# A change to a kernel

A Trainium2 kernel in raw Bass. Each change is traced through the code before it is run; then its result is given, and at the end why.

## The inputs

From the reference program:

~~~python
D_MODEL = 2048
BATCH = 1
SEQ = 256
DEPTH = 1
HEAD_DIM = 128
D_MIX = D_MODEL
N_MIX_HEADS = D_MIX // HEAD_DIM
RET_HEADS = N_MIX_HEADS // 4
GDN_HEADS = (N_MIX_HEADS - RET_HEADS) // 2
MOBA_HEADS = N_MIX_HEADS - RET_HEADS - GDN_HEADS
RET_W = RET_HEADS * HEAD_DIM
GDN_W = GDN_HEADS * HEAD_DIM
MOBA_W = MOBA_HEADS * HEAD_DIM
IN_WIDTH = 4 * RET_W + 4 * GDN_W + 2 * GDN_HEADS + 4 * MOBA_W
RET_CHUNK = 128
GDN_CHUNK = 64
GDN_CONV = 4
MOBA_BLOCK = 256
MOBA_TOP_K = 3
MOBA_Q_BLOCK = 64
RMS_EPS = 1e-6
kernel_name = 'hymba_style_retention_gdn_moba_block'
_drawn_inputs = setup_inputs
def setup_inputs(seed: int = 0) -> dict:
    key = jax.random.key(seed)
    ks = jax.random.split(key, 12)
    f32 = jnp.float32
    x = jax.random.normal(ks[0], (BATCH, SEQ, D_MODEL), f32)
    norm_w = 1.0 + 0.02 * jax.random.normal(ks[1], (DEPTH, D_MODEL), f32)
    w_in = jax.random.normal(ks[2], (DEPTH, D_MODEL, IN_WIDTH), f32) * D_MODEL ** -0.5
    conv_w = jax.random.normal(ks[3], (DEPTH, GDN_CONV, 3 * GDN_W), f32) * GDN_CONV ** -0.5
    a_log = jnp.log(jax.random.uniform(ks[4], (DEPTH, GDN_HEADS), f32, minval=1.0, maxval=16.0))
    dt = jnp.exp(jax.random.uniform(ks[5], (DEPTH, GDN_HEADS), f32,
                                    minval=math.log(1e-3), maxval=math.log(0.1)))
    dt_bias = dt + jnp.log(-jnp.expm1(-dt))
    ret_norm_w = 1.0 + 0.02 * jax.random.normal(ks[6], (DEPTH, RET_HEADS, HEAD_DIM), f32)
    gdn_norm_w = 1.0 + 0.02 * jax.random.normal(ks[7], (DEPTH, HEAD_DIM), f32)
    q_norm_w = 1.0 + 0.02 * jax.random.normal(ks[8], (DEPTH, HEAD_DIM), f32)
    k_norm_w = 1.0 + 0.02 * jax.random.normal(ks[9], (DEPTH, HEAD_DIM), f32)
    w_out = jax.random.normal(ks[10], (DEPTH, D_MIX, D_MODEL), f32) * D_MIX ** -0.5
    return {'x': x, 'norm_w': norm_w, 'w_in': w_in, 'conv_w': conv_w, 'a_log': a_log,
            'dt_bias': dt_bias, 'ret_norm_w': ret_norm_w, 'gdn_norm_w': gdn_norm_w,
            'q_norm_w': q_norm_w, 'k_norm_w': k_norm_w, 'w_out': w_out}
def setup_inputs(seed=0):
    import zlib
    import numpy as np
    out = dict(_drawn_inputs(seed))
    spreads = {}
    factors = {'norm_w': 3.392, 'ret_norm_w': 8.0, 'gdn_norm_w': 8.0, 'q_norm_w': 8.0, 'k_norm_w': 8.0}
    for name, (base, spread) in spreads.items():
        noise = np.random.default_rng([zlib.crc32(name.encode()), seed]).standard_normal(out[name].shape)
        drawn = base * np.exp(spread * noise) if base else spread * noise
        out[name] = jnp.asarray(drawn.astype(out[name].dtype))
    for name, factor in factors.items():
        out[name] = (out[name] * factor).astype(out[name].dtype)
    return out
~~~

## The kernel

This version passes the check below. Parts that the changes do not touch are left out, as marked.

~~~python
from contextlib import ExitStack
import numpy as np
import concourse.bass as bass
from concourse import mybir
F32 = mybir.dt.float32
F32R = mybir.dt.float32r
ALU = mybir.AluOpType
ACT = mybir.ActivationFunctionType
AX = mybir.AxisListType
P = 128
D = 2048
T = 256
C = T // P
KC = D // P
RET, GDN, MOBA = 4, 6, 6
RET_COL = 0
GDN_COL = 4 * RET * P
AB_COL = GDN_COL + 4 * GDN * P
MOBA_COL = AB_COL + 2 * GDN
AB = 2 * GDN
EPS = 1e-6
SCALE = float(P) ** -0.5
CONV = 4
PAD = CONV - 1
TK = 2
TPH = KC // TK
UPT = 4 * TK
HEADS = RET + GDN + MOBA
# ... lines 29 to 35 stand in the diff
LEVELS = 7
HALF = P // 2
HALVES = [(0, 0), (2, HALF), (1, 0), (3, HALF), (0, HALF), (2, 0), (1, HALF), (3, 0)]
K_ID, K_UP, K_ONE = 0, P, 2 * P
K_POW = 3 * P
K_FIRST = K_POW + 8
K_LEVEL = K_FIRST
K_DECAY = K_LEVEL + (LEVELS - 2) * HALF
K_DIST = K_DECAY + RET * P
K_FIRST_T = K_DIST + 3 * P
K_STACK = K_FIRST_T + HALF
K_KDEC = K_STACK + HALF
K_QDEC = K_KDEC + RET
K_COLS = K_QDEC + RET
R_NORM = 0
R_CONV = R_NORM + KC
R_RET = R_CONV + CONV * 3 * GDN
R_GDN = R_RET + RET
R_Q = R_GDN + 1
R_K = R_Q + 1
R_ROWS = R_K + 1
START = -10
U_GDN = {"gram": START, "ktr": 16, "vtok": 40, "t5": 64, "x6": 68, "y6": 72, "v0": 76, "s1": 81, "ks": 85, "v1": 90, "o": 95,
         "tr": 113}
for _l in range(1, LEVELS - 1):
    U_GDN[f"x{_l}"] = 12 * _l - 4
# ... lines 62 to 68 stand in the diff
    t = np.zeros((P, K_COLS), np.float64)
    p, c = np.arange(P)[:, None], np.arange(P)[None, :]
    t[:, K_ID:K_ID + P] = p == c
    t[:, K_UP:K_UP + P] = p <= c
    t[:, K_ONE:K_ONE + P] = 1
    c2 = np.arange(HALF)[None, :]
    for l in range(1, LEVELS - 1):
        b = 2 ** l
        t[:, K_LEVEL + (l - 1) * HALF:K_LEVEL + l * HALF] = ((p // b) % 2 == 1) & (c2 // b == p % HALF // b - 1)
    for h in range(RET):
        lg = np.log1p(-2.0 ** (-5.0 - h))
        t[:, K_DECAY + h * P:K_DECAY + (h + 1) * P] = np.where(c >= p, np.exp(np.maximum(c - p, 0) * lg), 0) * SCALE
# ... lines 81 to 89 left out
def layer(nc, x, norm_w, w_in, conv_w, a_log, dt_bias, ret_norm_w, gdn_norm_w, q_norm_w, k_norm_w, w_out,
          table, out):
    ctx = ExitStack()
    with ctx:
# ... lines 94 to 96 left out
        def S(name):
            if name not in sems:
                sems[name] = ctx.enter_context(nc.semaphore(name))
            return sems[name]
# ... lines 101 to 135 left out
        ab = sb("ab", [P, 16, C, GDN])
        wab_hi = sb("wab_hi", [P, KC, AB], F32R)
        wab_lo = sb("wab_lo", [P, KC, AB], F32R)
        bias = sb("bias", [P, 2, GDN])
# ... lines 140 to 186 left out
        def wait_used(eng, n):
# ... lines 188 to 190 left out
            elif g < HEADS and (g == 0 or q % 2):
                eng.wait_ge(S("proj_done"), 4 * g + q // 2 + 1)
            elif g < HEADS:
                eng.wait_ge(S("tile_used"), TPH - 1 + (g - 1) * TPH // 2 + q // 2 + 1)
            elif q < TPH - 1:
# ... lines 196 to 214 left out
        def _(sp):
# ... lines 216 to 218 left out
            def load(n):
# ... lines 220 to 223 left out
                elif n >= NRAW // 2:
                    sp.wait_ge(S("hT_psum"), 8)
                dst = w_raw[:, n % NRAW, :].rearrange("p (k n) -> p k n", k=TK)
                if group < HEADS:
                    kind, j = PAIRS[group // 2]
                    heads = {"gdn": GDN, "ret": RET, "moba": MOBA}[kind]
                    col = {"gdn": GDN_COL, "ret": RET_COL, "moba": MOBA_COL}[kind]
# ... lines 231 to 255 left out
            for n in range(TILES):
# ... lines 257 to 268 left out
                if n == NRAW - 1:
                    sp.dma_start(bias[:, 0, :], a_log[0:1, :].broadcast_to([P, GDN])).then_inc(S("bias_in"), 16)
                    sp.dma_start(bias[:, 1, :], dt_bias[0:1, :].broadcast_to([P, GDN])).then_inc(S("bias_in"), 16)
# ... lines 272 to 275 left out
        def _(act):
# ... lines 277 to 288 left out
            def first_tap(g, s):
                p, h = g // 2, g % 2
                j = PAIRS[p][1]
                act.wait_ge(S("evac"), 4 * g + s + 1)
                if j and s < 2:
                    act.wait_ge(S("silu_kq"), 4 * (j - 1) + 2 * h + 2)
                elif j:
                    act.wait_ge(S("silu_v"), j)
                act.activation(conv_at(h, {0: 1, 1: 0, 2: 2}[s]), raw[:, h, s, 0:T], ACT.Copy,
                               scale=pcol[:, R_CONV + s * GDN + 2 * j + h:][:, 0:1]).then_inc(S("tap"), 1)
            def send(n):
                g, c = n // 2, n % 2
                act.wait_ge(S("out_ready"), n + 1)
                act.dma_start(out[0, c * P:(c + 1) * P, g * 512:(g + 1) * 512],
                              sq[:, n % 2].rearrange("p c k t -> p (c k t)")).then_inc(S(f"out_sent{n % 2}"), 16)
            pos = [0]
            def advance(u):
                for v in range(pos[0], min(u, 64 * GROUPS)):
                    if finished(v):
# ... lines 308 to 314 stand in the diff
                    if v > 64 * HEADS and v % 64 == 0:
                        send(2 * (v // 64 - HEADS) - 2)
                        send(2 * (v // 64 - HEADS) - 1)
                pos[0] = max(pos[0], u)
            act.wait_ge(S("x0_in"), 16)
            act.activation(junk_a,
                           x_sb[:, 0, 0:1024], ACT.Square, accum_out=sm[:, 0:1]).then_inc(S("ss_act"), 1)
            act.wait_ge(S("x1_in"), 16)
            act.wait_ge(S("ss_act"), 1)
            act.activation(junk_a, x_sb[:, 1, 0:1024], ACT.Square, accum_out=sm[:, 2:3]).then_inc(S("ss_act"), 1)
            high_part(0)
            for k in range(KC):
# ... lines 327 to 337 left out
            act.activation(sm[:, 16:16 + GDN], bias[:, 0, :], ACT.Exp).then_inc(S("expa_done"), 1)
# ... lines 339 to 346 left out
            act.activation(ab[:, A_TB], mx[1][:, 0:2 * AB].rearrange("p (c h) -> p c h", c=C)[:, :, GDN:], ACT.Tanh,
# ... lines 348 to 364 left out
            def decay_exp(j):
                act.wait_ge(S("clip_done"), 4 * (j + 1))
                act.activation(ee[:, :, :], dd[:, :, :], ACT.Exp).then_inc(S("exp_decay"), 1)
            th3, cv3 = (b[:, :].rearrange("p (h s t) -> p h s t", h=2, s=3) for b in (th, cv))
            def tanh_kq(j, h):
                act.wait_ge(S("conv_kq"), 2 * j + h + 1)
                act.activation(th3[:, h, 0:2], cv3[:, h, 0:2], ACT.Tanh, scale=0.5).then_inc(S("tanh_kq"), 1)
            def square_first(j):
                act.wait_ge(S("silu_kq"), 4 * j + 2)
                act.activation(sq[:, 0], kq[:, 0], ACT.Square).then_inc(S("sq"), 1)
            def square_second(j):
                for i in range(2):
                    act.wait_ge(S("silu_kq"), 4 * j + 3 + i)
# ... lines 378 to 384 stand in the diff
                act.wait_ge(S("ktr"), j + 1)
                act.activation(ktok[:, :, :], mx[3][:, 0:2 * P].rearrange("p (h c) -> p h c", h=2), ACT.Copy).then_inc(S("ktok"), 1)
                act.wait_ge(S("conv_v"), 2 * j + 2)
                act.activation(th3[:, :, 2], cv3[:, :, 2], ACT.Tanh, scale=0.5).then_inc(S("tanh_v"), 1)
                advance(U["vtok"] + 2)
                act.wait_ge(S("vtok"), j + 1)
                act.wait_ge(S("g_scalars"), j + 1)
# ... lines 392 to 400 stand in the diff
                act.wait_ge(S("gs"), 6 * (j + 1))
                act.wait_ge(S("gtr"), j + 1)
# ... lines 403 to 410 stand in the diff
                    act.activation(v0[:, h, :], mx[3][:, h * P:(h + 1) * P], ACT.Copy,
                                   scale=sm[:, 124 + 2 * h:125 + 2 * h]).then_inc(S("v0"), 1)
                advance(U["s1"] + 1)
                act.wait_ge(S("s1_psum"), j + 1)
                act.activation(st[:, :, :], mx[1][:, 0:2 * P].rearrange("p (h c) -> p h c", h=2), ACT.Copy).then_inc(S("st"), 1)
                advance(U["v1"])
                act.wait_ge(S("v1_psum"), j + 1)
                for h in range(2):
                    act.activation(v1[:, h, :], mx[1][:, (2 + h) * P:(3 + h) * P], ACT.Copy,
                                   scale=sm[:, 125 + 2 * h:126 + 2 * h]).then_inc(S("v1"), 1)
                advance(U["o"] + 1)
# ... lines 422 to 432 stand in the diff
                act.wait_ge(S("os_full"), p + 1)
                for n in range(4):
                    act.wait_ge(S("os_sq"), 4 * p + n) if 4 * p + n else None
                    act.activation(sq_o[:, :], os_[:, n // 2, n % 2, :], ACT.Square,
                                   accum_out=sm[:, 48 + n:49 + n]).then_inc(S("os_sq"), 1)
            def mix_ret(p, j, base):
                U = {k: base + v for k, v in U_RET.items()}
                advance(U["gram"] + 2)
                act.wait_ge(S("r_vtok"), j + 1)
                act.activation(vr[:, :, :], four(mx[1][:, :]), ACT.Copy).then_inc(S("r_vr"), 1)
                for h in range(2):
                    act.activation(ktok[:, h, :], mx[2][:, h * P:(h + 1) * P], ACT.Copy,
                                   scale=cst[:, K_KDEC + 2 * j + h:K_KDEC + 2 * j + h + 1]).then_inc(S("r_ktok"), 1)
                advance(U["s1"])
                act.wait_ge(S("r_s1_psum"), j + 1)
                act.activation(st[:, :, :], mx[3][:, 0:2 * P].rearrange("p (h c) -> p h c", h=2), ACT.Copy).then_inc(S("r_st"), 1)
                advance(U["o"] - 2)
                gate_tanh(p)
                advance(U["o"] + 2)
                act.wait_ge(S("o_psum"), p + 1)
                act.activation(os_[:, :, :, :], mx[2][:, :].rearrange("p (h c e) -> p h c e", h=2, c=C), ACT.Copy).then_inc(S("os"), 1)
# ... lines 454 to 459 stand in the diff
                pr = th[:, 6 * P:12 * P].rearrange("p (h c) -> p h c", h=2)
                advance(U["nrm"])
                for h in range(2):
                    act.wait_ge(S("m_tr"), 2 * j + h + 1)
                    act.activation(sq[:, h].rearrange("p c k t -> p (c k t)"), mx[(3, 2)[h]][:, :], ACT.Square).then_inc(S("m_sq"), 1)
                act.wait_ge(S("m_vtok"), j + 1)
                act.activation(vr[:, :, :], four(mx[1][:, :]), ACT.Copy).then_inc(S("m_vr"), 1)
                advance(U["bc"])
                gate_tanh(p)
                advance(U["score"])
                act.wait_ge(S("score"), j + 1)
                for h in range(2):
# ... lines 472 to 485 left out
                split_y(p, Y_BLOCK["moba"] + 2 * j)
            tanh_kq(0, 0)
            advance(U_FIRST + 4)
            decay_exp(0)
            square_first(0)
            tanh_kq(0, 1)
            square_second(0)
            for p, (kind, j) in enumerate(PAIRS):
                {"gdn": mix_gdn, "ret": mix_ret, "moba": mix_moba}[kind](p, j, 128 * (p + 1) + (LATE if p == 0 else 0))
# ... lines 495 to 500 left out
        def _(pool):
# ... lines 502 to 514 left out
            def raw_free(g, s):
# ... lines 516 to 518 left out
                kind, j = PAIRS[p - 1]
                if s == 3:
                    pool.wait_ge(S("zg"), p)
                elif kind == "gdn":
                    pool.wait_ge(S("conv_v" if s == 2 else "conv_kq"), 2 * j + h + 1)
                elif kind == "ret":
# ... lines 525 to 533 left out
            def advance(u):
                for v in range(pos[0], min(u, 64 * HEADS + 1)):
                    if finished(v):
                        add_halves(*finished(v))
                pos[0] = max(pos[0], u)
# ... lines 539 to 541 left out
            def mix_gdn(p, j, base):
# ... lines 543 to 546 left out
                pool.wait_ge(S("g_norm"), j + 1)
# ... lines 548 to 551 left out
                split_y(p, Y_BLOCK["gdn"] + 2 * j)
            def mix_ret(p, j, base):
# ... lines 554 to 556 left out
                split_y(p, Y_BLOCK["ret"] + 2 * j)
            def mix_moba(p, j, base):
# ... lines 559 to 562 left out
                split_y(p, Y_BLOCK["moba"] + 2 * j)
            for p, (kind, j) in enumerate(PAIRS):
                {"gdn": mix_gdn, "ret": mix_ret, "moba": mix_moba}[kind](p, j, 128 * (p + 1) + (LATE if p == 0 else 0))
        @block.vector
        def _(dve):
# ... lines 568 to 576 left out
            def advance(u):
                for v in range(pos[0], min(u, 64 * GROUPS)):
                    n = v // UPT + LEAD
                    if v % UPT == LOW_AT and n < TILES:
                        low_part(dve, n, "lo_vec")
                    if v > 64 * HEADS and v % 64 == 0:
                        residual(2 * (v // 64 - HEADS) - 2)
                        residual(2 * (v // 64 - HEADS) - 1)
                pos[0] = max(pos[0], u)
# ... lines 586 to 627 left out
            def conv(j, h, s):
                dst = conv_at(h, {0: 1, 1: 0, 2: 2}[s])
                dve.wait_ge(S("tap"), 6 * j + 3 * h + s + 1)
                for k in range(1, CONV):
                    tap = pcol[:, R_CONV + k * 3 * GDN + s * GDN + 2 * j + h:][:, 0:1]
                    if k > 1:
                        conv_step[0] += 1
                        ins.then_inc(S("conv_step"), 1)
                        dve.wait_ge(S("conv_step"), conv_step[0])
                    ins = dve.scalar_tensor_tensor(dst, raw[:, h, s, k:k + T], tap, dst, ALU.mult, ALU.add)
                ins.then_inc(S(("conv_q", "conv_kq", "conv_v")[s]), 1)
# ... lines 639 to 643 left out
            for sec in range(3):
                conv(0, 0, sec)
# ... lines 646 to 650 left out
            def over_chunks(ap):
                return ap.unsqueeze(1).broadcast_to([P, C, GDN])
            dve.wait_ge(S("bias_in"), 2 * 16)
            dve.wait_ge(S("tanh_b"), 1)
            link(dve.tensor_tensor(ab[:, A_Z], mx[1][:, 0:2 * AB].rearrange("p (c h) -> p c h", c=C)[:, :, 0:GDN],
# ... lines 656 to 669 left out
            link(dve.tensor_tensor(ab[:, A_T2], ab[:, A_T2], over_chunks(sm[:, 16:16 + GDN]), ALU.mult))
# ... lines 671 to 675 left out
            link(dve.tensor_copy(ab[:, A_GC], mx[1][:, 0:C * GDN].rearrange("p (c h) -> p c h", c=C)))
            link(dve.tensor_scalar(ab[:, A_NGC], ab[:, A_GC], -1.0, None, ALU.mult))
            dve.tensor_tensor(ab[:, A_T2, 0, :], mx[1][:, C * GDN:(C + 1) * GDN], ab[:, A_GC, 0, :], ALU.subtract).then_inc(S("gc_done"), 1)
            dve.wait_ge(S("egc_done"), 2)
            link(dve.tensor_scalar(ab[:, A_NEGC], ab[:, A_EGC], -1.0, None, ALU.mult))
            link(dve.tensor_tensor(sm[:, 22:23], pcol[:, R_Q:R_Q + 1], pcol[:, R_K:R_K + 1], ALU.mult))
            dve.tensor_scalar(sm[:, 23:24], sm[:, 22:23], SCALE, None, ALU.mult).then_inc(S("wqk"), 1)
            dve.tensor_scalar(sm[:, 96:96 + RET + 1], pcol[:, R_RET:R_GDN + 1], 0.5, None, ALU.mult).then_inc(S("halfw"), 1)
            def gate(p):
                dve.wait_ge(S("tanh_z"), p + 1)
                dve.scalar_tensor_tensor(zg[:, p % 2, :, :], zg[:, p % 2, :, :], 1.0, raw[:, :, 3, PAD:], ALU.add, ALU.mult).then_inc(S("zg"), 1)
            def mean_square(p, gdn):
                dve.wait_ge(S("os_sq"), 4 * p + 4)
                if gdn:
                    dve.tensor_tensor(sm[:, 104:108], sm[:, 48:52], sm[:, 112:116], ALU.mult).then_inc(S("o_ms0"), 1)
                    dve.wait_ge(S("o_ms0"), p + 1)
                    dve.tensor_scalar(sm[:, 52:56], sm[:, 104:108], EPS, None, ALU.add).then_inc(S("o_ms"), 1)
                else:
                    dve.tensor_scalar(sm[:, 52:56], sm[:, 48:52], 1.0 / P, EPS, ALU.mult, ALU.add).then_inc(S("o_ms"), 1)
            def norm_out(p, gdn):
                dve.wait_ge(S("o_pow"), p + 1)
                if gdn:
                    dve.tensor_tensor(sm[:, 60:64], sm[:, 56:60], sm[:, 108:112], ALU.mult).then_inc(S("o_fac"), 1)
                else:
                    dve.tensor_copy(sm[:, 60:64], sm[:, 56:60]).then_inc(S("o_fac"), 1)
                dve.wait_ge(S("o_fac"), p + 1)
                dve.tensor_tensor(on[:, :, :, :].rearrange("p h c e -> p (h c) e"), os_[:, :, :, :].rearrange("p h c e -> p (h c) e"),
                                  sm[:, 60:64].unsqueeze(2).broadcast_to([P, 4, P]), ALU.mult).then_inc(S("on"), 1)
            def silu_kq(j, h):
                dve.wait_ge(S("tanh_kq"), 2 * j + h + 1)
                for i in range(2):
                    dve.scalar_tensor_tensor(kq[:, h, :, i, :], th3[:, h, i].rearrange("p (c t) -> p c t", c=C), 1.0,
                                             cv3[:, h, i].rearrange("p (c t) -> p c t", c=C), ALU.add, ALU.mult).then_inc(S("silu_kq"), 1)
            def decay_clip(j):
                dve.wait_ge(S("gcb"), j + 1)
                for n in range(4):
                    h, c = n // 2, n % 2
                    dve.tensor_scalar(dd[:, n, :], mx[3][:, n * P:(n + 1) * P], ab[:, A_NGC, c, 2 * j + h:2 * j + h + 1], 0.0,
                                      ALU.add, ALU.min).then_inc(S("clip_done"), 1)
            def decay_mask(j):
                dve.wait_ge(S("exp_decay"), j + 1)
# ... lines 717 to 723 stand in the diff
                dve.tensor_scalar(nk, mx[3][:, 0:4], 4 * EPS, None, ALU.add).then_inc(S("g_nk"), 1)
                dve.wait_ge(S("g_nk"), j + 1)
                link(dve.reciprocal(sm[:, 120:124], nk))
                link(dve.tensor_tensor(coef, sm[:, 120:124].rearrange("p (h c) -> p h c", h=2),
                                       ab[:, A_BETA, :, 2 * j:2 * j + 2].rearrange("p c h -> p h c"), ALU.mult))
                dve.wait_ge(S("er1"), j + 1)
                dve.wait_ge(S("gram"), j + 1)
                for n in range(4):
                    at = (n % 2) * T
                    dve.scalar_tensor_tensor(mT[:, n, :], mx[n // 2][:, at:at + P], sm[:, 124 + n:125 + n], er[:, n, :],
                                             ALU.mult, ALU.mult).then_inc(S("mt"), 1)
                dve.wait_ge(S("mt"), 4 * j + 4)
                for a in (0, HALF):
                    first = cst[a:a + HALF, K_FIRST_T:K_FIRST_T + HALF].unsqueeze(1).broadcast_to([HALF, 4, HALF])
                    dve.tensor_tensor(gs[a:a + HALF, :, :], mT[a:a + HALF, :, a:a + HALF], first, ALU.mult).then_inc(S("gs_pairs"), 1)
# ... lines 739 to 752 left out
                def query_norm():
                    dve.wait_ge(S("g_pow"), 2 * j + 2)
                    link(dve.tensor_scalar(sm[:, 108:112], rq, SCALE, None, ALU.mult))
                    dve.scalar_tensor_tensor(sm[:, 112:116], sm[:, 108:112], 1.0 / P, sm[:, 108:112], ALU.mult, ALU.mult).then_inc(S("g_q2"), 1)
                advance(base - 3)
                for l in range(1, LEVELS):
                    dve.wait_ge(S("x_psum"), (LEVELS - 1) * j + l)
                    if l < LEVELS - 1:
                        mask = cst[:, K_LEVEL + (l - 1) * HALF:K_LEVEL + l * HALF].unsqueeze(1).unsqueeze(1)
                        dve.tensor_tensor(two_banks(xs[:, :, :]), solve_psum(0), mask.broadcast_to([P, 2, 2, HALF]),
                                          ALU.mult).then_inc(S("xs"), 1)
                    else:
# ... lines 765 to 774 stand in the diff
                    if l < LEVELS - 1:
                        dve.tensor_tensor(two_banks(gs[:, :, :]), two_banks(gs[:, :, :]), solve_psum(1), ALU.subtract).then_inc(S("gs"), 1)
                        if l < 5:
                            turn(l)
                        if l == 1:
                            advance(base + 5)
                        elif l == 2:
                            dve.wait_ge(S("tanh_v"), j + 1)
                            dve.scalar_tensor_tensor(vT[:, :, :], th3[:, :, 2], 1.0, cv3[:, :, 2], ALU.add, ALU.mult).then_inc(S("silu_v"), 1)
                            scalars()
                            gate(p)
                            advance(base + 21)
                        elif l == 3:
                            dve.wait_ge(S("ktok"), j + 1)
                            dve.tensor_scalar(sm[:, 28:32], mx[3][:, 2 * P:2 * P + 4], 4 * EPS, None, ALU.add).then_inc(S("g_norm"), 1)
                            advance(base + 29)
# ... lines 791 to 805 stand in the diff
                for h in range(2):
                    dve.tensor_scalar(v0s[:, h, :], mx[3][:, h * P:(h + 1) * P], sm[:, 116 + h:117 + h], None, ALU.mult).then_inc(S("v0s"), 1)
                advance(base + 77)
                dve.wait_ge(S("ks_psum"), j + 1)
                dve.wait_ge(S("vr"), 4 * j + 4)
# ... lines 811 to 834 stand in the diff
                dve.wait_ge(S("otr"), p + 1)
                dve.wait_ge(S("zg"), p + 1)
                for h in range(2):
                    ins = dve.scalar_tensor_tensor(yf[:, h, :], psum[:, h * T:(h + 1) * T], weights[h], zg[:, p % 2, h, :], ALU.mult, ALU.mult)
                    if h == 1:
                        ins.then_inc(S("yf_done"), 1)
            def mix_ret(p, j, base):
                U = {k: base + v for k, v in U_RET.items()}
                advance(base - 11)
                dve.wait_ge(S("r_gram"), j + 1)
                for h in range(2):
                    dec = cst[:, K_DECAY + (2 * j + h) * P:K_DECAY + (2 * j + h + 1) * P].unsqueeze(1).broadcast_to([P, C, P])
                    dve.tensor_tensor(aT[:, 2 * h:2 * h + 2, :], mx[0][:, h * T:(h + 1) * T].rearrange("p (c t) -> p c t", c=C), dec,
                                      ALU.mult).then_inc(S("r_at"), 1)
                advance(U["o"])
                dve.wait_ge(S("os"), p + 1)
                for h in range(2):
                    ins = dve.scalar_tensor_tensor(os_[:, h, 1, :], mx[3][:, (2 + h) * P:(3 + h) * P],
                                                   cst[:, K_QDEC + 2 * j + h:K_QDEC + 2 * j + h + 1],
                                                   os_[:, h, 1, :], ALU.mult, ALU.add)
                ins.then_inc(S("os_full"), 1)
                mean_square(p, False)
                gate(p)
# ... lines 858 to 863 stand in the diff
                pr = th[:, 6 * P:12 * P].rearrange("p (h c) -> p h c", h=2)
                advance(U["nrm"])
                for h in range(2):
                    dve.wait_ge(S("m_sq"), 2 * j + h + 1)
                    dve.tensor_reduce(sm[:, 118 + 4 * h:122 + 4 * h], sq[:, h].rearrange("p c k t -> p (c k) t"), AX.X, ALU.add).then_inc(S("m_nrm"), 1)
                dve.wait_ge(S("m_nrm"), 2 * j + 2)
                dve.tensor_scalar(sm[:, 80:88], sm[:, 118:126], 1.0 / P, EPS, ALU.mult, ALU.add).then_inc(S("m_norm"), 1)
                advance(U["bc"])
                dve.wait_ge(S("m_bc"), j + 1)
                for h in range(2):
                    dve.scalar_tensor_tensor(vT[:, h, :], raw[:, h, 1, PAD:], sm[:, 23:24], mx[2][:, h * T:(h + 1) * T], ALU.mult, ALU.mult).then_inc(S("knT"), 1)
                gate(p)
# ... lines 876 to 902 left out
            conv(0, 1, 0)
            advance(U_FIRST)
            decay_clip(0)
            silu_kq(0, 0)
            conv(0, 1, 1)
            decay_mask(0)
            advance(U_FIRST + 6)
            silu_kq(0, 1)
            for p, (kind, j) in enumerate(PAIRS):
                {"gdn": mix_gdn, "ret": mix_ret, "moba": mix_moba}[kind](p, j, 128 * (p + 1) + (LATE if p == 0 else 0))
# ... lines 913 to 916 left out
        def _(pe):
            pos = [0]
            def unit(v):
# ... lines 920 to 923 left out
                if g < HEADS:
                    s, kc = place(t, r)
                    first, last = kc == 0, kc == KC - 1
                    if first and g < 2:
                        pe.wait_ge(S("h_tmp"), s + 1)
                    if first and g:
# ... lines 930 to 937 left out
                    else:
                        pe.matmul(pj[s][:, :], high, hT[:, kc].rearrange("p a t -> p (a t)"), start=first, stop=False)
                        ins = pe.matmul(pj[s][:, 0:T], low, hT[:, kc, 0, :], start=False, stop=False)
                else:
# ... lines 942 to 945 left out
                    first, last = kc == 0, kc == KC - 1
                    bank = pj[(2 * (g - HEADS) + c) % 4]
                    if first and half == 0:
                        if g < HEADS + 2:
                            pe.wait_ge(S("ev_done"), 4 * (HEADS - 1) + 2 * (g - HEADS) + c + 1)
                        else:
                            pe.wait_ge(S("out_ready"), 2 * (g - HEADS - 2) + c + 1)
                    if kc % 2 == 0 and half == 0 and c == 0 and g == HEADS:
                        block_ready(kc // 2)
                    tok = slice(c * P, (c + 1) * P)
                    if half == 0:
                        ins = pe.matmul(bank[:, :], yT[:, kc, 0, tok], hi[:, k, :], start=first, stop=False)
                    else:
                        pe.matmul(bank[:, :], yT[:, kc, 1, tok], hi[:, k, :], start=False, stop=False)
                        ins = pe.matmul(bank[:, :], yT[:, kc, 0, tok], lo[:, k, :], start=False, stop=last)
                        if last:
                            ins.then_inc(S("out_psum"), 1)
# ... lines 963 to 971 stand in the diff
                    unit(v)
                pos[0] = max(pos[0], u)
            def x_blocks(b, c):
                for k in range(2 * b, 2 * b + 2):
                    ins = pe.transpose((pj + mx)[b][:, k % 2 * T + c * P:k % 2 * T + (c + 1) * P],
                                       x_sb[:, c, k * P:(k + 1) * P], ident)
                return ins
            pe.wait_ge(S("cst_in"), 16)
            pe.wait_ge(S("x0_in"), 16)
            for b in range(7):
                x_blocks(b, 0)
# ... lines 983 to 995 left out
            stream(64)
# ... lines 997 to 1004 left out
            stream(68)
# ... lines 1006 to 1011 left out
            stream(88)
            pe.wait_ge(S("g_done"), 1)
            for c in range(C):
                pe.matmul(mx[1][:, c * GDN:(c + 1) * GDN], upper, ab[:, A_G, c, :], start=True, stop=True)
            pe.matmul(mx[1][:, C * GDN:(C + 1) * GDN], ones, ab[:, A_G, 0, :], start=True, stop=True).then_inc(S("cum_psum"), 1)
            def decay_rows(j):
                for n in range(4):
                    h, c = n // 2, n % 2
                    ins = pe.transpose(mx[3][:, n * P:(n + 1) * P], ab[:, A_GC, c, 2 * j + h:2 * j + h + 1].broadcast_to([P, P]), ident)
                ins.then_inc(S("gcb"), 1)
            def mix_gdn(p, j, base):
                U = {k: base + v for k, v in U_GDN.items()}
                stream(U["gram"])
                def sums(first, i):
                    for h in range(2):
                        for c in range(C):
                            at = first + 2 * h + c
# ... lines 1029 to 1036 stand in the diff
                    for c in range(C):
                        ins = pe.matmul(mx[h][:, c * T:(c + 1) * T], kq[:, h, c, 0, :], kq[:, h, c].rearrange("p k t -> p (k t)"),
                                        start=True, stop=True)
                ins.then_inc(S("gram"), 1)
                for l in range(1, LEVELS):
                    stream(U[f"x{l}"])
                    if l < LEVELS - 1:
                        pe.wait_ge(S("gm"), 5 * j + l)
                    else:
                        pe.wait_ge(S("gm_last"), j + 1)
                    if l == 1:
                        pe.wait_ge(S("at"), 2 * j + 2)
# ... lines 1049 to 1055 left out
                    stream(U[f"y{l}"])
# ... lines 1057 to 1065 left out
                    if l == 1:
                        stream(U["ktr"])
                        pe.wait_ge(S("sq"), 3 * j + 3)
                        pe.wait_ge(S("g_nk"), j + 1)
                        for h in range(2):
                            pe.transpose(mx[3][:, h * P:(h + 1) * P], kq[:, h, 0, 0, :], ident)
                        sums(2 * P, 1).then_inc(S("ktr"), 1)
                    if l == 3:
                        stream(U["vtok"])
                        pe.wait_ge(S("silu_v"), j + 1)
                        if p:
                            pe.wait_ge(S("yf_done"), p)
# ... lines 1078 to 1086 stand in the diff
                        pe.wait_ge(S("gs"), 6 * (j + 1))
                        for n in range(4):
                            ins = pe.matmul(mx[2][0:HALF, n * HALF:(n + 1) * HALF], gs[0:HALF, n, :], ident[0:HALF, 0:HALF], start=True, stop=True)
                        ins.then_inc(S("gtr"), 1)
                stream(U["v0"])
# ... lines 1092 to 1098 stand in the diff
                stream(U["s1"])
                pe.wait_ge(S("v0s"), 2 * j + 2)
                for h in range(2):
                    ins = pe.matmul(mx[1][:, h * P:(h + 1) * P], ktok[:, h, :], v0s[:, h, :], start=True, stop=True)
                ins.then_inc(S("s1_psum"), 1)
                stream(U["ks"])
                pe.wait_ge(S("st"), j + 1)
                for h in range(2):
                    pe.matmul(mx[0][:, h * P:(h + 1) * P], kq[:, h, 1, 0, :], st[:, h, :], start=True, stop=True)
                    ins = pe.matmul(mx[0][:, (2 + h) * P:(3 + h) * P], kq[:, h, 1, 1, :], st[:, h, :], start=True, stop=True)
                ins.then_inc(S("ks_psum"), 1)
                stream(U["v1"])
# ... lines 1111 to 1114 left out
                stream(U["o"])
# ... lines 1116 to 1121 left out
                stream(U["tr"])
# ... lines 1123 to 1128 left out
            def mix_ret(p, j, base):
                U = {k: base + v for k, v in U_RET.items()}
                stream(U["gram"])
# ... lines 1132 to 1144 left out
                stream(U["s1"])
                pe.wait_ge(S("r_vr"), j + 1)
                pe.wait_ge(S("r_ktok"), 2 * j + 2)
                for h in range(2):
                    ins = pe.matmul(mx[3][:, h * P:(h + 1) * P], ktok[:, h, :], vr[:, 2 * h, :], start=True, stop=True)
                ins.then_inc(S("r_s1_psum"), 1)
                stream(U["qs"])
                pe.wait_ge(S("r_st"), j + 1)
                for h in range(2):
                    pe.matmul(mx[3][:, (2 + h) * P:(3 + h) * P], chunk_in(h, 0, 1), st[:, h, :], start=True, stop=True)
                pe.wait_ge(S("r_at"), 2 * j + 2)
                for n in range(4):
                    ins = pe.matmul(mx[2][:, n * P:(n + 1) * P], aT[:, n, :], vr[:, n, :], start=True, stop=True)
# ... lines 1158 to 1163 stand in the diff
                pt = [kq[:, h].rearrange("p c k t -> p (c k t)") for h in range(2)]
                stream(U["nrm"])
                pe.wait_ge(S("evac"), 8 * p + 7)
                pe.wait_ge(S("yf_done"), p)
                for h in range(2):
                    for n in range(4):
                        ins = pe.transpose(mx[(3, 2)[h]][:, n * P:(n + 1) * P], chunk_in(h, n // 2, n % 2), ident)
                    ins.then_inc(S("m_tr"), 1)
                for n in range(4):
                    ins = pe.transpose(mx[1][:, n * P:(n + 1) * P], chunk_in(n // 2, 2, n % 2), ident)
                ins.then_inc(S("m_vtok"), 1)
                stream(U["bc"])
# ... lines 1176 to 1180 left out
                stream(U["score"])
# ... lines 1182 to 1187 left out
                stream(U["pt"])
# ... lines 1189 to 1193 left out
                stream(U["o"])
# ... lines 1195 to 1201 left out
            stream(U_FIRST)
            pe.wait_ge(S("gc_done"), 1)
            decay_rows(0)
            for p, (kind, j) in enumerate(PAIRS):
                {"gdn": mix_gdn, "ret": mix_ret, "moba": mix_moba}[kind](p, j, 128 * (p + 1) + (LATE if p == 0 else 0))
            stream(64 * GROUPS)
_INS = ['x', 'norm_w', 'w_in', 'conv_w', 'a_log', 'dt_bias', 'ret_norm_w', 'gdn_norm_w', 'q_norm_w', 'k_norm_w',
        'w_out']
def kernel(**inputs):
# ... lines 1211 to 1216 left out
    for name in _INS:
        a = _np.ascontiguousarray(inputs[name])
        arrays[f"in_{name}_dram"] = a
        args.append(nc.dram_tensor(f"in_{name}_dram", a.shape, _mybir.dt.from_np(a.dtype), kind="ExternalInput").ap())
    arrays["table_dram"] = constants()
    args.append(nc.dram_tensor("table_dram", (P, K_COLS), F32, kind="ExternalInput").ap())
    args.append(nc.dram_tensor("out_0_dram", (1, T, D), F32, kind="ExternalOutput").ap())
# ... lines 1224 to 1226 left out
~~~

## The check

Each version is built for the chip and then run in the instruction-level simulator with its race detector on. The run must end, and the outputs must be finite and agree with the reference within bounds. A version can fail by a data race, a semaphore race, a deadlock, NaN or inf, wrong values, a read of memory that it has not written, or a refusal by the build. The simulator fills memory that was never written with NaN and refuses most reads of bytes that still belong to an earlier tile. The race detector takes semaphore waits and drains, with what follows from them, as order. Queue order serves between TensorE's matmuls and transposes, except in the row-tile case below; on another engine it does not order a compute instruction's write after an earlier compute instruction's read, whatever the distance. It also counts as data races, when nothing orders them, two engines on one PSUM bank and 32-partition quadrant, reads included; two matmuls from different row tiles of one tiling mode into one bank and quadrant; and two Pool instructions in which different Q7 cores both read or both write the same 16 partitions, the cores being counted from each operand's start partition. A wait on an engine's compute instruction covers its earlier compute instructions. Most reads of SBUF or PSUM bytes last written under another tensor's name are refused, padding included.

## Change 1, to the kernel above

~~~diff
--- before.py
+++ after.py
@@ -29,7 +29,7 @@
 GROUPS = HEADS + D // 512
 NRAW, NSPLIT, LEAD = 8, 4, 3
 TILES = GROUPS * TPH
-PAIRS = [("gdn", 0), ("gdn", 1), ("gdn", 2), ("ret", 0), ("ret", 1), ("moba", 0), ("moba", 1), ("moba", 2)]
+PAIRS = [("gdn", 0), ("ret", 0), ("gdn", 1), ("ret", 1), ("gdn", 2), ("moba", 0), ("moba", 1), ("moba", 2)]
 Y_BLOCK = {"ret": 0, "gdn": RET, "moba": RET + GDN}
 POOL_LO = (0, 2)
 LOW_AT = 4
@@ -62,7 +62,7 @@
     U_GDN[f"y{_l}"] = 12 * _l
 U_FIRST = 100
 LATE = 8
-U_RET = {"gram": -6, "s1": 2, "qs": 10, "o": 10, "tr": 30}
+U_RET = {"gram": -6, "s1": 2, "qs": 10, "o": 10, "tr": 30, "decay": 50}
 U_MOBA = {"nrm": -6, "bc": 8, "score": 14, "pt": 32, "o": 40}
 TAP_AFTER = 6
 def constants():
@@ -308,7 +308,7 @@
                         evacuate(*finished(v))
                     if v > 64 and finished(v - TAP_AFTER):
                         g, s = finished(v - TAP_AFTER)
-                        if 0 < g < GDN and s < 3:
+                        if g and PAIRS[g // 2][0] == "gdn" and s < 3:
                             first_tap(g, s)
                     if v % UPT == 0 and v // UPT + LEAD < TILES:
                         high_part(v // UPT + LEAD)
@@ -378,7 +378,6 @@
                     act.activation(sq[:, 1, :, i, :], kq[:, 1, :, i, :], ACT.Square).then_inc(S("sq"), 1)
             def mix_gdn(p, j, base):
                 U = {k: base + v for k, v in U_GDN.items()}
-                more = j + 1 < GDN // 2
                 advance(U["ktr"] - 4)
                 gate_tanh(p)
                 advance(U["ktr"] + 2)
@@ -392,9 +391,6 @@
                 for n in range(4):
                     act.activation(vr[:, n, :], mx[2][:, n * P:(n + 1) * P], ACT.Copy,
                                    scale=sm[:, 40 + n:41 + n]).then_inc(S("vr"), 1)
-                if more:
-                    advance(U["y4"])
-                    tanh_kq(j + 1, 0)
                 if j == 0:
                     act.wait_ge(S("wide_zero"), 1)
                 advance(U["t5"])
@@ -403,8 +399,6 @@
                 act.activation(gm[0:HALF, :, :], mx[2][0:HALF, 0:4 * HALF].rearrange("p (n c) -> p n c", n=4), ACT.Copy).then_inc(S("gm_last"), 1)
                 for a in (0, HALF):
                     act.activation(gt[a:a + HALF, :, a:a + HALF], gs[a:a + HALF, :, :], ACT.Copy).then_inc(S("gt_wide"), 1)
-                if more:
-                    decay_exp(j + 1)
                 advance(U["v0"] + 1)
                 act.wait_ge(S("v0s"), 2 * j + 2)
                 for h in range(2):
@@ -422,11 +416,6 @@
                 act.wait_ge(S("o_psum"), p + 1)
                 act.activation(os_[:, :, :, :], mx[2][:, :].rearrange("p (h c e) -> p h c e", h=2, c=C), ACT.Copy).then_inc(S("os"), 1)
                 squares(p)
-                if more:
-                    square_first(j + 1)
-                    advance(base + 109)
-                    tanh_kq(j + 1, 1)
-                    square_second(j + 1)
                 advance(U["tr"] + 4)
                 split_y(p, Y_BLOCK["gdn"] + 2 * j)
             def squares(p):
@@ -454,6 +443,14 @@
                 squares(p)
                 advance(U["tr"])
                 split_y(p, Y_BLOCK["ret"] + 2 * j)
+                advance(base + 48)
+                tanh_kq(j + 1, 0)
+                advance(U["decay"] + 5)
+                decay_exp(j + 1)
+                square_first(j + 1)
+                advance(base + 109)
+                tanh_kq(j + 1, 1)
+                square_second(j + 1)
             def mix_moba(p, j, base):
                 U = {k: base + v for k, v in U_MOBA.items()}
                 lg = th[:, 0:6 * P].rearrange("p (h c) -> p h c", h=2)
@@ -717,7 +714,6 @@
                 dve.tensor_tensor(er[:, :, :], ee[:, :, :], upper.unsqueeze(1).broadcast_to([P, 4, P]), ALU.mult).then_inc(S("er1"), 1)
             def mix_gdn(p, j, base):
                 U = {k: base + v for k, v in U_GDN.items()}
-                more = j + 1 < GDN // 2
                 advance(base - 11)
                 nk, rk, rq, coef = sm[:, 24:28], sm[:, 32:36], sm[:, 36:40], sm[:, 124:128].rearrange("p (h c) -> p h c", h=2)
                 dve.wait_ge(S("k_norm"), j + 1)
@@ -765,10 +761,6 @@
                         dve.tensor_copy(two_banks(xs[HALF:P, :, :]), solve_psum(0)[HALF:P]).then_inc(S("xs"), 1)
                     if l == 1:
                         conv(j, 1, 2)
-                    elif l == 3 and more:
-                        conv(j + 1, 0, 0)
-                    elif l == 4 and more:
-                        conv(j + 1, 0, 1)
                     else:
                         advance(base + {2: 13, 3: 29, 4: 37, 5: 53, 6: 61}[l])
                     dve.wait_ge(S("y_psum"), (LEVELS - 1) * j + l)
@@ -791,15 +783,10 @@
                         elif l == 4:
                             advance(base + 45)
                         elif l == 5:
-                            if more:
-                                decay_clip(j + 1)
-                                conv(j + 1, 0, 2)
                             advance(base + 53)
                     else:
                         dve.tensor_scalar(two_banks(gt[0:HALF, :, HALF:P]), solve_psum(1)[0:HALF], -1.0, None, ALU.mult).then_inc(S("gt_done"), 1)
                         query_norm()
-                        if more:
-                            decay_mask(j + 1)
                         advance(base + 69)
                 dve.wait_ge(S("v0_psum"), j + 1)
                 dve.wait_ge(S("g_el"), j + 1)
@@ -811,24 +798,16 @@
                 for h in range(2):
                     dve.scalar_tensor_tensor(vr[:, 2 * h + 1, :], mx[0][:, h * P:(h + 1) * P], ab[:, A_NEGC, 1, 2 * j + h:2 * j + h + 1],
                                              vr[:, 2 * h + 1, :], ALU.mult, ALU.add).then_inc(S("vr1"), 1)
-                if more:
-                    conv(j + 1, 1, 0)
                 advance(base + 85)
                 dve.wait_ge(S("os"), p + 1)
                 for h in range(2):
                     ins = dve.scalar_tensor_tensor(os_[:, h, 1, :], mx[0][:, (2 + h) * P:(3 + h) * P], ab[:, A_EGC, 1, 2 * j + h:2 * j + h + 1],
                                                    os_[:, h, 1, :], ALU.mult, ALU.add)
                 ins.then_inc(S("os_full"), 1)
-                if more:
-                    silu_kq(j + 1, 0)
                 advance(base + 93)
                 mean_square(p, True)
-                if more:
-                    conv(j + 1, 1, 1)
                 advance(base + 101)
                 norm_out(p, True)
-                if more:
-                    silu_kq(j + 1, 1)
                 advance(base + 109)
                 gated_pair(p, mx[2], [sm[:, 96 + RET:97 + RET]] * 2)
             def gated_pair(p, psum, weights):
@@ -858,6 +837,21 @@
                 norm_out(p, False)
                 advance(U["tr"])
                 gated_pair(p, mx[0], [sm[:, 96 + 2 * j + h:97 + 2 * j + h] for h in range(2)])
+                conv(j + 1, 0, 0)
+                advance(base + 41)
+                conv(j + 1, 0, 1)
+                advance(base + 53)
+                decay_clip(j + 1)
+                silu_kq(j + 1, 0)
+                advance(base + 61)
+                conv(j + 1, 0, 2)
+                decay_mask(j + 1)
+                advance(base + 93)
+                conv(j + 1, 1, 0)
+                advance(base + 101)
+                conv(j + 1, 1, 1)
+                advance(base + 109)
+                silu_kq(j + 1, 1)
             def mix_moba(p, j, base):
                 U = {k: base + v for k, v in U_MOBA.items()}
                 lg = th[:, 0:6 * P].rearrange("p (h c) -> p h c", h=2)
@@ -963,9 +957,8 @@
                 if r == UPT - 1 and not last:
                     ins.then_inc(S("tile_used"), 1)
             def block_ready(b):
-                order = {"ret": 3, "gdn": 0, "moba": 5}
-                kind = "ret" if b < 2 else "gdn" if b < 5 else "moba"
-                p = order[kind] + b - {"ret": 0, "gdn": 2, "moba": 5}[kind]
+                kind, first = ("ret", 0) if b < 2 else ("gdn", 2) if b < 5 else ("moba", 5)
+                p = PAIRS.index((kind, b - first))
                 pe.wait_ge(S("y_lo"), p + 1)
             def stream(u):
                 for v in range(pos[0], min(u, 64 * GROUPS)):
@@ -1029,8 +1022,7 @@
                             ins = pe.matmul(mx[3][:, at:at + 1], sq[:, h, c, i, :], ones[:, 0:1], start=True, stop=True)
                     return ins
                 pe.wait_ge(S("sq"), 3 * j + 2)
-                if j == 0:
-                    pe.wait_ge(S("clip_done"), 4)
+                pe.wait_ge(S("clip_done"), 4 * j + 4)
                 sums(0, 0).then_inc(S("k_norm"), 1)
                 pe.wait_ge(S("silu_kq"), 4 * j + 4)
                 for h in range(2):
@@ -1078,9 +1070,6 @@
                         for n in range(4):
                             ins = pe.transpose(mx[2][:, n * P:(n + 1) * P], vT[:, n // 2, (n % 2) * P:(n % 2 + 1) * P], ident)
                         ins.then_inc(S("vtok"), 1)
-                    if l == 4 and j + 1 < GDN // 2:
-                        pe.wait_ge(S("g_norm"), j + 1)
-                        decay_rows(j + 1)
                     if l == LEVELS - 2:
                         stream(U[f"t{l}"])
                         pe.wait_ge(S("vr"), 4 * j + 4)
@@ -1092,7 +1081,6 @@
                 pe.wait_ge(S("gt_wide"), 2 * j + 2)
                 pe.wait_ge(S("gt_done"), j + 1)
                 pe.wait_ge(S("g_norm"), j + 1)
-                pe.wait_ge(S("clip_done"), 4 * min(j + 2, GDN // 2))
                 for h in range(2):
                     ins = pe.matmul(mx[3][:, h * P:(h + 1) * P], gt[:, 2 * h, :], vr[:, 2 * h, :], start=True, stop=True)
                 ins.then_inc(S("v0_psum"), 1)
@@ -1158,6 +1146,9 @@
                 ins.then_inc(S("o_psum"), 1)
                 stream(U["tr"])
                 out_transposes(p, mx[0])
+                stream(U["decay"])
+                pe.wait_ge(S("os_full"), p + 1)
+                decay_rows(j + 1)
             def mix_moba(p, j, base):
                 U = {k: base + v for k, v in U_MOBA.items()}
                 pr = th[:, 6 * P:12 * P].rearrange("p (h c) -> p h c", h=2)
~~~

### Trace

1. Hunks in order.
 - `PAIRS` becomes gdn0, ret0, gdn1, ret1, gdn2, moba0-2. It drives weight columns, `raw` reuse and bases.
 - `U_RET` gains `"decay": 50`.
 - ACT: the tap guard now asks for a gdn pair. `mix_gdn` loses `tanh_kq`, `decay_exp` and the squares of j+1; `mix_ret` gains them (cv, th, dd, ee, kq, sq).
 - DVE: the convs, clip, mask and silu of j+1 move from `mix_gdn` to `mix_ret`.
 - PE: `block_ready` uses `PAIRS.index`; `clip_done >= 4*j+4` now holds for every j; `decay_rows(j+1)` into mx[3] moves to ret after `os_full`; the v0 `clip_done` wait and the l == 4 `g_norm` wait go.

2. Does j+1 always name a gdn pair and get prepared once? Pair 0 is prepared before the loop. ret0 (p=1) prepares j=1 and ret1 (p=3) prepares j=2, which are gdn at p=2 and p=4. No third ret exists, so j+1 stays at most 2.

3. Tap counts. The guard admits g = 1, 4, 5, 8, 9; g=0 is the start-up head. At three taps each, g=4 yields taps 7-9 and g=5 yields 10-12. `conv(1,0,0)` waits 6+0+0+1 = 7, and `conv(2,1,2)` waits 12+3+2+1 = 18. They match. In `first_tap`, g=4 waits `silu_kq` 2 and g=5 waits 4, both met before the loop; s=2 waits `silu_v` 1, met at l == 2 of gdn0. g=8 waits `silu_kq` 6, raised in ret0. Could g reach past the list? `evacuate(*finished(v))` takes the same result over the output units, so `finished` must be false there; its body is left out.

4. Could the new order lock DVE and ACT? Take ret0, base 256, offsets from base. `wait_used` ties section s to tile 2s+1, so the sections of g=4 end near 16, 32, 48, 64, and taps come 6 later.
 - DVE after `gated_pair` at 30 runs `conv(1,0,0)`; its tap comes near 22, already within ACT's `advance(U["tr"])`.
 - `advance(base + 41)` has its last low part at 36, fed by ACT's high part at 32, inside ACT's `advance(base + 48)`. `conv(1,0,1)` needs the tap near 38, in the same range. ACT then waits `conv_kq` 3, which that conv gives.
 - DVE `advance(base + 53)` needs the high part at 48. ACT issues it in `advance(U["decay"] + 5)`, after `tanh_kq`, whose source is already done.
 - DVE `decay_clip(1)` waits `gcb` 2; PE gives it at 50, having waited only `os_full` 2. Tile 6's low part comes from offset 28, so PE can reach 50.
 - ACT `decay_exp(1)` waits `clip_done` 8; `square_first` waits `silu_kq` 6. DVE issues both before `advance(base + 61)`, whose low part at 60 needs the high part at 56, in ACT's following advance to 109.
 - `conv(1,0,2)` needs the tap near 54 and `conv(1,1,0)` the one near 86, both before 109. `conv(1,1,1)` needs the one near 102, also before 109. ACT then waits `conv_kq` 4, then `silu_kq` 7 and 8.
 No cycle. In ret1 every count rises by one pair.

5. mx[3] in ret: DVE's last read there is the `os_full` instruction. ACT's `r_st` read precedes `os`, for which DVE waited, so PE's `os_full` wait covers both. Next, `sums(0, 0)` of gdn1 writes mx[3] after `clip_done` 8, past all four clip reads.

6. mx[0] now has a new neighbour: ret's `out_transposes(p, mx[0])` is read by `gated_pair`, and gdn1's gram writes mx[0]. Nothing beside the gram names `yf_done`. Is that read ordered? DVE issues `gated_pair` before `decay_clip(j + 1)`, and a wait on an instruction covers its earlier ones; `clip_done >= 4 * j + 4` therefore closes it. mx[1] was read by ACT for `r_vr`, before `os`. mx[2] was read for `os`, and vtok waits `yf_done` p.

7. Removed waits. v0's `clip_done` guarded decay rows that are no longer in mx[3] inside gdn. The `g_norm` wait at l == 4 belonged to those rows. v0 still waits `g_norm`, and DVE waited `ktok` before it, so ACT's and DVE's reads of mx[3] are past.

8. SBUF reuse by the moved work.
 - cv: taps wait for the old silu.
 - th: `tanh_kq(j+1)` waits a `conv_kq` issued on DVE after `silu_kq(j)` and `silu_v(j)`.
 - dd: DVE waited `exp_decay` j+1 earlier.
 - ee: ACT waits `clip_done`, later on DVE than the previous mask.
 - er: DVE's mT reads are closed by `dve.wait_ge(S("mt"), 4 * j + 4)`, which matters since the queue does not order a later write.
 - kq: PE's ks reads precede `ks_psum`, waited by DVE. ACT's squares reach DVE through `k_norm` and the sums' `sq` waits.
 - sq: the second sums precede `ktr`, waited by ACT.

9. ret after gdn0. ktok: ACT waited `s1_psum`. vr and aT: ACT waited `o_psum`, and DVE waited `os`. The PE waits before ret's gram are left out. gdn0 runs with base 136, so its tr is at 249 and ret's gram at 250; the positions do not cross. g=3's section 2 ends near 240, so gram inputs can arrive.

10. gdn1 after ret0: PE's ret reads of ktok, vr and st precede `o_psum`, which ACT waited before any gdn1 write. aT's gdn writer is left out.

11. moba0 directly after gdn2 is new. PE waits `yf_done` p = 5 before writing mx[3], mx[2], mx[1]. That covers DVE's read of mx[2], and through `os` and `os_sq` ACT's v1 read of mx[1]. DVE's write of `sm[:, 118:126]` overlaps gdn's 120:128. It follows `m_sq`, which follows `m_tr` and so `yf_done`; ACT's scale reads and DVE's own are all past.

12. raw: `raw_free` picks its kind from `PAIRS[p - 1]`. gdn's branch counts by j, and `zg` by p; ret's branch is left out. DVE convs for gdn1 use 3, 4, matching 2*j+h+1.

13. Output side: block 0 gives p=1 (`y_lo` 2), block 1 p=3 (4), blocks 2-4 p = 0, 2, 4, blocks 5-7 p = 5-7. Pairs finish in p order, so each count means its pair is done. Weight columns and `Y_BLOCK` follow kind and j, so values stay the same.

14. The l == 3 and l == 4 slots of DVE now take `advance(base + 29)` and `advance(base + 37)`; the low part at 36 needs ACT's high part at 32, inside ACT's advance to vtok+2 = 42, before its `vtok` wait. No lock.

15. Weighing: no fault follows from the printed lines. The riskiest access is gdn's gram into mx[0] after ret's output transposes, closed by `pe.wait_ge(S("clip_done"), 4 * j + 4)` with DVE's `gated_pair` issued earlier. What remains open is the unprinted ret waits and buffer aliases. The forecast is a pass.

Verdict before the run: it passes the check (chance of passing: 84 in 100).

### Result

The version deadlocked.

~~~text
DeadlockException: Deadlock detected!
simulate(): machine quiescent with 47 timeline(s) still parked — deadlock:
  core 0 I-1046: parked on SemWait { wait: SyncWait { sync_type: semaphore, id: 175, ant_name: Some("yf_done"), wait_mode: sem_ge_imm, wait_value: Some(3), wait_reg: None }, receive_overhead_ns: 8 }
  core 0 I-1725: parked on SemWait { wait: SyncWait { sync_type: semaphore, id: 202, ant_name: Some("o_ms"), wait_mode: sem_ge_imm, wait_value: Some(3), wait_reg: None }, receive_overhead_ns: 35 }
  core 0 I-2381: parked on SemWait { wait: SyncWait { sync_type: semaphore, id: 241, ant_name: Some("o_ms0"), wait_mode: sem_ge_imm, wait_value: Some(3), wait_reg: None }, receive_overhead_ns: 7 }
  core 0 I-274: parked on SemWait { wait: SyncWait { sync_type: semaphore, id: 117, ant_name: Some("lo_vec"), wait_mode: sem_ge_imm, wait_value: Some(62), wait_reg: None }, receive_overhead_ns: 0 }
[cut]
~~~

## Trying a fix

The message shows a wait for `o_ms0` at 3, one for `o_ms` at 3 and one for `yf_done` at 3. `mean_square` raises `o_ms0` only in its `if gdn:` branch, then waits for `p + 1`. In the old `PAIRS` the gdn pairs stood at p = 0, 1, 2, so p + 1 equalled the gdn count. The new `PAIRS` puts gdn1 at p = 2: gdn0 and gdn1 have raised `o_ms0` to 2, ret0 none, and DVE waits for 3 with nobody left to raise it. The instruction behind that wait raises `o_ms`, and `yf_done` comes later on DVE, so both stay at 2. gdn2 would wait for 5 with 3. A repair must count gdn pairs, by `PAIRS[p][1] + 1`; raising `o_ms0` in ret would only add false signals. `o_ms`, `o_fac` and `os_full` are raised in ret too, so p fits.

~~~diff
--- before.py
+++ after.py
@@ -686,5 +686,5 @@
                 if gdn:
                     dve.tensor_tensor(sm[:, 104:108], sm[:, 48:52], sm[:, 112:116], ALU.mult).then_inc(S("o_ms0"), 1)
-                    dve.wait_ge(S("o_ms0"), p + 1)
+                    dve.wait_ge(S("o_ms0"), PAIRS[p][1] + 1)
                     dve.tensor_scalar(sm[:, 52:56], sm[:, 104:108], EPS, None, ALU.add).then_inc(S("o_ms"), 1)
                 else:
~~~

The waits become 1, 2 and 3 for gdn0, gdn1 and gdn2, each the value that the preceding instruction raises, so the scalar step still reads finished sums and DVE goes on. No semaphore or buffer is added. The risk is what the hang hid: ret1 and gdn2 repeat an order already reached, but moba0 directly after gdn2 has not run, and its waits are partly left out. The trace's printed ordering there holds, so a pass is likely. Chance of passing: 83 in 100.

The patched version passed the check.

The run confirms that a wait by gdn index ends the deadlock and that no race or wrong value lay behind it in the simulator; the patched version was not run on a chip. The patch cures the fault: the wait still orders the product before the `EPS` add, with no extra order and nothing of the change given up. The printed lines show no other place to mend. The try's "must" and "only add false signals" were too strict: `o_ms0` raised once in each ret pair would also bring the count to p + 1 at the gdn pair's own product (not run).

## Why change 1 failed

The deciding rule is the code's own arithmetic: a wait for at least a count can end only if that many increments can be issued without the waiting engine's later instructions. Here the next increment lies behind the wait on the same DVE stream. A chip would hang too: the Trainium skill's page "Debugging Trainium Hangs" names unsatisfiable semaphore waits as a cause (not run).

The trace in hindsight. Step 1 listed the new order of `PAIRS`, yet no step checked the `o_ms0` wait in `mean_square`, an unchanged helper that `mix_gdn` calls as `mean_square(p, True)`. Step 4 wrote "No cycle" after tracing only ret0. Its sentence that in ret1 every count rises by one pair was false: PE's wait on `os_full` counts by p and rises by two, from 2 to 4. Step 13 has the p order right, but took for granted that every pair finishes. Step 15's statement that no fault follows from the printed lines was false, since the increment and the wait are both printed; it named only unprinted ret waits and buffer aliases as open.

The assumption was that every semaphore indexed by p is incremented once per pair. Step 12 said that `zg` counts by p, which holds in the printed `mix_gdn`, `mix_ret` and `mix_moba`, since each calls `gate(p)`. For `o_ms0` the printed `if gdn:` encloses both the increment and the wait, so counting at the second gdn pair would have shown the shortfall before the run.

To carry over. When a change reorders a list whose position p serves as a wait count, recount each semaphore whose wait counts by p, in unchanged helpers too: the increments issued by that wait must reach its value. Where some entries before it make none, the wait can take a count of the entries that do, or those entries can be given an increment.
